# A change to a kernel

A Trainium2 kernel in raw Bass. Each change is traced through the code before it is run; then its result is given, and at the end why.

## The inputs

From the reference program:

~~~python
D_MODEL = 1024
BATCH = 1
SEQ = 512
DEPTH = 1
DEC_BATCH = 8
DEC_SEQ = 8
PAST_LEN = 256
PAGE_SIZE = 128
N_HEADS = 8
N_KV = 2
GROUP = N_HEADS // N_KV
HEAD_DIM = 64
ATTN_W = N_HEADS * HEAD_DIM
KV_W = N_KV * HEAD_DIM
CMP_LEN = 32
CMP_STRIDE = 16
SEL_LEN = 64
N_SEL = 8
WINDOW = 512
Q_BLOCK = 128
FORCE_BONUS = 1000.0
CONV_CH = D_MODEL // 2
CONV_WIDTH = 31
D_FF = 2816
FFN_CONV_WIDTH = 3
IN_W = ATTN_W + 6 * KV_W + 3 * N_HEADS + 2 * CONV_CH + 2 * D_MODEL
EPS = 1e-6
NEG = -1e30
TINY = 1e-30
kernel_name = "nsa_conformer_gated_hybrid_step"
~~~

The reference program's inputs, by name, type and shape:

~~~text
x_prompt: float32 [1, 512, 1024]
x_sample: float32 [8, 8, 1024]
cache_kv: float32 [1, 20, 128, 4, 2, 64]
state_kv_win: float32 [1, 8, 256, 2, 2, 64]
state_conv: float32 [1, 8, 30, 512]
state_ffn: float32 [1, 8, 2, 5632]
page_table: int32 [8, 2]
norm_mix_pre: float32 [1, 1024]
norm_mix_post: float32 [1, 1024]
norm_ffn_pre: float32 [1, 1024]
norm_ffn_post: float32 [1, 1024]
w_in: float32 [1, 1024, 4376]
w_phi_k: float32 [1, 2048, 64]
b_phi_k: float32 [1, 64]
w_phi_v: float32 [1, 2048, 64]
b_phi_v: float32 [1, 64]
w_attn_out: float32 [1, 512, 1024]
conv_w: float32 [1, 31, 512]
conv_b: float32 [1, 512]
conv_ln_g: float32 [1, 512]
conv_ln_b: float32 [1, 512]
w_conv_out: float32 [1, 512, 1024]
w_out: float32 [1, 1024, 1024]
w_up: float32 [1, 1024, 5632]
ffn_conv_w: float32 [1, 3, 5632]
ffn_conv_b: float32 [1, 5632]
w_down: float32 [1, 2816, 1024]
~~~

## The kernel

This version passes the check below. Parts that the changes do not touch are left out, as marked.

~~~python
from contextlib import ExitStack
import concourse.bass as bass
from concourse import mybir
F32 = mybir.dt.float32
F32R = mybir.dt.float32r
BF16 = mybir.dt.bfloat16
I32 = mybir.dt.int32
ALU = mybir.AluOpType
ACT = mybir.ActivationFunctionType
AX = mybir.AxisListType
P = 128
D = 1024
KT = D // P
SEQ = 512
DB, DT = 8, 8
NS = DB * DT
NT = SEQ + NS
TT = 5
HALF = NT // 2
PAST = 256
PAGE = 128
NPG = DB * PAST // PAGE
HEADS, KVH, G, HD = 8, 2, 4, 64
CL, CS = 32, 16
NCP = (SEQ - CL) // CS + 1
NCS = (PAST + DT - CL) // CS + 1
CC_T = SEQ + DB * PAST
NCALL = (CC_T - CL) // CS + 1
CH = 512
CT = CH // P
CW = 31
HIST = CW - 1
SB_S = HIST + DT
EXT = HIST + SEQ + DB * SB_S
FF = 2816
FT = FF // P
FW = 3
UEXT = 2 + SEQ + DB * (2 + DT)
CEXT = UEXT - 2
EPS = 1e-6
NEG = -1e30
TINY = 1e-30
OFF_KV = 512
OFF_GATE = OFF_KV + 6 * 128
OFF_GLU = OFF_GATE + 24
OFF_MRG = OFF_GLU + 2 * CH
IN_W = OFF_MRG + 2 * D
ROWS = [P] * 4 + [NS]
P_FW = 0
P_CW = P_FW + FW * 2 * FT
P_FB = P_CW + CW * CT
P_CB = P_FB + 2 * FT
P_GPRE = P_CB + CT
P_GFFN = P_GPRE + KT
P_LNG = P_GFFN + KT
P_LNB = P_LNG + CT
P_ALL = P_LNB + CT
S_GLU = 0
S_KV = S_GLU + 2 * CT
S_Q = S_KV + 6
S_GATE = S_Q + 4
S_G1 = S_GATE + 1
S_G0 = S_G1 + KT
S_MRG = S_G0 + KT
S_OUT = S_MRG + KT
S_UP = S_OUT + KT
S_DOWN = S_UP + 2 * FT
S_END = S_DOWN + FT
KV_SLOT = (2, 3, 0, 4, 1, 5)
S_CMP_K = S_KV + 1
S_CST = S_KV + 5
S_CMP_V = S_Q + 1
S_TOK = S_Q
S_GTOK = S_G1 + 1
S_GSEL = S_G1 + 3
S_VC = S_G1 + 5
LN_MEAN, LN_XC, LN_SQ, LN_VAR, LN_TAKE = (13, 29), (14, 30), (15, 31), (45, 47), (46, 48)
SEQ_GROUPS = [(0, 3), (3, 3), (6, 2)]
AHEAD = 1
def slot_dmas(s):
    if S_Q <= s < S_GATE:
        return 2
    if S_MRG <= s < S_OUT:
        return 3
    return 1
def raw_value(s):
    return 16 * sum(slot_dmas(x) for x in range(s % 2, s + 1, 2))
UNITS = [(4 + hf, 0, g, c) for hf in range(2) for c in (0, 1, 2) for g in range(KVH)]
UNITS += [(i, r, g, c) for i in (3, 2, 1, 0) for r in range(G) for c in (1, 2) for g in range(KVH)]
NU = len(UNITS)
NPAIR = NU // 2
LAST = [max(n for n, u in enumerate(UNITS) if u[0] == q) for q in range(6)]
LN_ADD = (4, 6, 8, 36, 38, 40)
LN_ROOT, LN_NORM, LN_SWISH = NU, NU, NU + 6
FIRST = [min(n for n, u in enumerate(UNITS) if u[0] == q) for q in range(6)]
def tap_plan():
    plan, done = [], [0, 0, 0]
    for s in range(S_G0):
        new = list(done)
        for _ in range(4):
            ready = [c for c in range(3) if s >= 2 * (c + 1) and new[c] < CW]
            if ready:
                new[min(ready, key=lambda c: new[c])] += 1
        plan.append([(c, done[c], new[c]) for c in range(3)])
        done = new
    assert done == [CW] * 3
    return plan
TAPS = tap_plan()
def place(q):
    return 5 - q if q < 4 else q - 4
FILL = [(2, 2)] * 6 + [(1, 1)] * 16 + [(2, 1), (2, 1), (2, 0)] * 2 + [(2, 2)] * 10 + [(4, 4), (2, 2), (2, 2)]
def fill_at(p, place):
    x = sum(a + b for a, b in FILL[:p])
    return (x, x + FILL[p][0]) if place == 0 else (x + FILL[p][0], x + sum(FILL[p]))
FILL_END = [min(p for p in range(len(FILL)) if fill_at(p, 1)[1] >= 8 * (j + 1)) for j in range(2 * KT)]
assert sum(a + b for a, b in FILL) == 16 * KT and len(FILL) == NPAIR + 3
assert all(fill_at(p, 1)[1] == 8 * (j + 1) for j, p in enumerate(FILL_END))
def width(n):
    q, _, _, c = UNITS[n]
    return (q + 1) * P if q < 4 else (DB * NCS if c == 0 else PAST + NS)
def build_layer(nc, x_prompt, x_sample, cache_kv, state_kv_win, state_conv, state_ffn, page_table,
# ... lines 122 to 127 left out
    with ctx:
        base = (nc.sbuf_base + 63) // 32 * 32
        def at(name, shape, dt, col):
            return nc.alloc_sbuf_tensor_at(name, shape, dt, offset=base + 4 * col)
        A = 0
        B = A + 2 * KT * NT
        C = B + 6 * 1024
        DD = C + 4 * NT
        E = DD + 6 * NT
        FV = E + TT * 768
        GK = FV + NPG * P
        H = GK + 2 * DB * PAST
        I = H + NPG * P
        J = I + 4096 + 2 * CC_T + 2 * 768
        K = J + CT * EXT + CT * NT + 8
# ... lines 143 to 149 left out
        qT = at("qT", [P, G, NT], F32, C)
# ... lines 151 to 173 left out
        sc = at("sc", [P, HEADS, NCP], F32, I + 9728)
# ... lines 175 to 213 left out
        used = [K]
        def small(name, shape, dt=F32):
            cols = 1
            for d in shape[1:]:
                cols *= d
            if dt == BF16:
                cols = (cols + 1) // 2
            t = at(name, shape, dt, used[0])
            used[0] += (cols + 7) // 8 * 8
            return t
# ... lines 224 to 231 left out
        cneg = small("cneg", [P, 4, NCP])
        c01 = small("c01", [P, 4, NCP])
        mean_w = small("mean_w", [P, P])
        par = small("par", [P, P_ALL])
        bphi = small("bphi", [P, 2])
        ss = small("ss", [P, TT])
        ssh = small("ssh", [P, 2, TT])
        rstd = small("rstd", [P, TT])
        nmax = small("nmax", [P, NU])
        esum = small("esum", [P, NU])
        rinv = small("rinv", [P, NU])
        gtok = small("gtok", [P, TT, 24])
        gsel4 = small("gsel4", [P, 2, 6, G])
        gsel = small("gsel", [P, 2, 6])
        kcmp = small("kcmp", [P, NCP + DB * NCS])
        vcmpT = small("vcmpT", [P, NCP + DB * NCS])
        vcp = small("vcp", [NCP, P])
        vcs = small("vcs", [DB * NCS, P])
        qs = small("qs", [P, 2, P])
        cmax = small("cmax", [P, HEADS])
        csum = small("csum", [P, HEADS])
        cgate = small("cgate", [P, HEADS])
        ptab = small("ptab", [1, NPG], I32)
        pT3 = at("pT3", [P, 512], F32, used[0])
        sfT = small("sfT", [P, 2 * FT, 2 * DB])
        pT_at = [pT[:, 0, :], pT[:, 1, :], pT[:, 2, :], pT3[:, :]]
        assert base + 4 * used[0] <= nc.sbuf_usable_end, (base + 4 * used[0], nc.sbuf_usable_end)
        ps = ctx.enter_context(nc.psum_tensor("ps", [P, 8, 512], F32))
        pf = ps[:, :, :].rearrange("p b n -> p (b n)")
        LO = 512 - HALF
        def pair(q, a=0, b=NT, m=P):
            return pf[0:m, 1024 * q + LO + a:1024 * q + LO + b]
        def sem(name):
            return ctx.enter_context(nc.semaphore(name))
        raw_in = [sem("raw_in0"), sem("raw_in1")]
        hi_done = sem("hi_done")
        lo_done = sem("lo_done")
        slot_used = sem("slot_used")
        par_in = sem("par_in")
        scv_in = sem("scv_in")
        x_in = [sem(f"x_in{i}") for i in range(TT)]
        ptab_in = sem("ptab_in")
        bphi_in = sem("bphi_in")
        page_in = [sem("page_in0"), sem("page_in1")]
        phi_in = sem("phi_in")
        pool_init = sem("pool_init")
        const_ok = sem("const_ok")
        par_t = sem("par_t")
        par_ok = sem("par_ok")
# ... lines 281 to 301 left out
        q_ok = sem("q_ok")
        gt_ok = sem("gt_ok")
        mid_t = sem("mid_t")
        gtok_ok = sem("gtok_ok")
        g1_ok = sem("g1_ok")
        g0_full = sem("g0_full")
        g0_ev = sem("g0_ev")
        ktok_t = sem("ktok_t")
        ktok_ok = sem("ktok_ok")
        cst_t = sem("cst_t")
        cst_ok = sem("cst_ok")
        cst_out = sem("cst_out")
        kv_out = sem("kv_out")
        win_out = sem("win_out")
        cmp_mm = sem("cmp_mm")
        cmp_part = sem("cmp_part")
        cmp_sum = sem("cmp_sum")
        cmp_ok = sem("cmp_ok")
        vc_t = sem("vc_t")
        vc_ok = sem("vc_ok")
        rsel_ok = sem("rsel_ok")
        gsel_mm = sem("gsel_mm")
        gsel_ok = sem("gsel_ok")
        qs_ok = sem("qs_ok")
        s_full = sem("s_full")
        nmax_ok = sem("nmax_ok")
        exp_ok = sem("exp_ok")
        rinv_ok = sem("rinv_ok")
        scaled = sem("scaled")
        pt_full = sem("pt_full")
        pt_part = sem("pt_part")
        pt_ok = sem("pt_ok")
        pt_odd = sem("pt_odd")
        pt_half = sem("pt_half")
        pv_done = sem("pv_done")
        cs_half = sem("cs_half")
        cs_full = sem("cs_full")
        cs_step = sem("cs_step")
        ce_in = sem("ce_in")
        ce_ok = sem("ce_ok")
        pc_ok = sem("pc_ok")
        pct_full = sem("pct_full")
        pct_ok = sem("pct_ok")
        oh_ok = sem("oh_ok")
        ol_ok = sem("ol_ok")
        ln_mean = sem("ln_mean")
        ln_sum = sem("ln_sum")
        ln_xc = sem("ln_xc")
        ln_sq = sem("ln_sq")
        ln_var = sem("ln_var")
        ln_step = sem("ln_step")
        ln_rs = sem("ln_rs")
        ln_xn = sem("ln_xn")
        silu_ok = sem("silu_ok")
# ... lines 356 to 422 left out
        def out_w(st):
            if st < 2:
                b = (S_OUT + st) % 2
                return wh[:, b, :], wl[:, b, :]
            if st < 4:
                return wo1[:, st - 2, 0, :], wo1[:, st - 2, 1, :]
            if st < 6:
                return wo2[:, st - 4, 0, :], wo2[:, st - 4, 1, :]
            return wo3[:, st - 6, :], wo3[:, 2, :] if st == 6 else wo4[:, :]
        def out_ps(i):
            q = 1024 * (i if i < 4 else 2)
            return pf[0:ROWS[i], q:q + D]
        def z2_ps(i):
            q = 1024 * (0, 1, 3, 1, 3)[i]
            return pf[:, q:q + KT * ROWS[i]].rearrange("p (k t) -> p k t", t=ROWS[i])
        def z2_piece(n):
            i, a, b, h, c0 = ((0, 0, P, 0, 0), (1, 0, P, 0, P), (2, 0, 32, 0, 2 * P), (2, 32, P, 1, 0),
                              (3, 0, P, 1, 96), (4, 0, NS, 1, 96 + P))[n]
            return i, z2_ps(i)[:, :, a:b], z2[:, h, 0, :, c0:c0 + b - a], z2[:, h, 1, :, c0:c0 + b - a]
        def tap(c, l, part):
            w = par[:, P_CW + l * CT + c:P_CW + l * CT + c + 1]
            if part == 0:
                return w, ext[:, c, l:l + SEQ], yc[:, c, 0:SEQ]
            return (w, ext[:, c, HIST + SEQ:EXT].rearrange("p (b t) -> p b t", t=SB_S)[:, :, l:l + DT],
                    yc[:, c, SEQ:NT].rearrange("p (b t) -> p b t", t=DT))
# ... lines 448 to 453 left out
            def ring_free(s):
                sp.wait_ge(hi_done, s - 1)
                sp.wait_ge(lo_done, s - 1)
            def col_tile(s, v, c0, n=P):
                if s >= 2:
                    ring_free(s)
                dst = rawk[:, s % 2] if n == P else raw[:, s % 2, 0:KT * n].rearrange("p (k n) -> p k n", n=n)
                sp.dma_start(dst, v[:, :, c0:c0 + n]).then_inc(raw_in[s % 2], 16)
# ... lines 462 to 510 left out
        def _(pool):
            pool.sem_inc(h_mul, AHEAD)
            pool.dma_start(ptab[:, :], page_table.rearrange("b j -> (b j)").unsqueeze(0)).then_inc(ptab_in, 16)
            init = [0]
            def fill(t, v):
                pool.wait_ge(pool_init, init[0])
                nc.gpsimd.memset(t, v).then_inc(pool_init, 1)
                init[0] += 1
            def select(t, op, fillv, b0, pattern, cm):
                pool.wait_ge(pool_init, init[0])
                nc.gpsimd.affine_select(out=t, in_=t, compare_op=op, fill=fillv, base=b0, pattern=pattern,
                                        channel_multiplier=cm).then_inc(pool_init, 1)
                init[0] += 1
            fill(ident[:, :], 0.0)
            select(ident[:, :], ALU.not_equal, 1.0, 0, [[-1, P]], 1)
            pool.wait_ge(pool_init, init[0])
            nc.gpsimd.tensor_copy(identb[:, :], ident[:, :]).then_inc(const_ok, 1)
            pool.wait_ge(ptab_in, 16)
            def load_page(n):
                if n >= 2:
                    pool.wait_ge(past_t, n - 1)
                    pool.wait_ge(vcopy, 2 * (n - 1))
                pg = pool.value_load(ptab[0:1, n:n + 1], min_val=0, max_val=cache_kv.shape[1] - 1)
                pool.dma_start(page[:, n % 2, 0:512], cache_v[bass.ds(pg, 1)].rearrange("a t n -> (a t) n"))\
                    .then_inc(page_in[n % 2], 16)
                pool.dma_start(page[:, n % 2, 512:768], swin_v[n]).then_inc(page_in[n % 2], 16)
# ... lines 537 to 539 left out
            select(causal[:, :], ALU.is_ge, NEG, 0, [[-1, P]], 1)
            fill(rowsel[:, :, :], 1.0)
            for g in range(KVH):
                select(rowsel[g * HD:(g + 1) * HD, :, :].rearrange("k h p -> k (h p)"), ALU.is_equal, 0.0, 0,
                       [[-DT, DB], [0, G], [-1, DT]], 1)
            fill(newmask[:, :], 0.0)
            for g in range(KVH):
                rows = slice(g * HD, (g + 1) * HD)
                select(newmask[rows, :], ALU.is_ge, NEG, 0, [[-1, NS]], 1)
                select(newmask[rows, :], ALU.is_ge, NEG, DT - 1, [[DT, DB], [0, DT]], -1)
            fill(cmpmask[:, :], 0.0)
            for g in range(KVH):
                rows = slice(g * HD, (g + 1) * HD)
                select(cmpmask[rows, :], ALU.is_ge, NEG, 0, [[-DT, DB], [0, NCS]], 1)
                select(cmpmask[rows, :], ALU.is_ge, NEG, DT - 1, [[DT, DB], [0, NCS]], -1)
            fill(rselT[:, :], 1.0)
            select(rselT[:, :], ALU.is_equal, 0.0, 0, [[0, 4], [-1, G], [0, DT]], 1)
            fill(cneg[:, :, :], 0.0)
            select(cneg[:, :, :], ALU.is_ge, NEG, 1 - CL, [[P, 4], [-CS, NCP]], 1)
            fill(c01[:, :, :], 1.0)
            select(c01[:, :, :], ALU.is_ge, 0.0, 1 - CL, [[P, 4], [-CS, NCP]], 1)
            pool.wait_ge(pool_init, init[0])
            nc.gpsimd.memset(mean_w[:, :], 1.0 / CH).then_inc(const_ok, 1)
            for j, w in enumerate((w_phi_k, w_phi_v)):
                v = w[0].rearrange("(f t h) e -> h f t e", f=2, h=HD)
                for g in range(KVH):
                    for f in range(2):
                        pool.dma_start(phi[g * HD:(g + 1) * HD, j, :, f ^ g, :], v[:, f]).then_inc(phi_in, 16)
            for g in range(KVH):
                for q, b in enumerate((b_phi_k, b_phi_v)):
                    pool.dma_start(bphi[g * HD:(g + 1) * HD, q:q + 1], b[0].unsqueeze(1)).then_inc(bphi_in, 16)
            for n in range(NPG):
                pool.wait_ge(page_in[n % 2], 32 * (n // 2 + 1))
                nc.gpsimd.tensor_copy(vsel[:, n, :], page[:, n % 2, 384:512]).then_inc(vcopy, 1)
                nc.gpsimd.tensor_copy(vwin[:, n, :], page[:, n % 2, 640:768]).then_inc(vcopy, 1)
                if n + 2 < NPG:
                    load_page(n + 2)
            pool.dma_start(wins_v[:, 0:PAST, :], state_kv_win[0].rearrange("b t a g h -> b t (a g h)"))\
                .then_inc(win_out, 16)
            for j in range(2):
# ... lines 580 to 589 left out
            for n, (q, r, g, c) in enumerate(UNITS):
# ... lines 591 to 595 left out
                if n in LN_ADD:
# ... lines 597 to 607 left out
                    nc.gpsimd.tensor_tensor(lnv[:, :], src[:, 0, :] if j % 3 == 0 else lnv[:, :], src[:, j % 3 + 1, :],
                                            ALU.add).then_inc(ln_sum, 1)
            pool.wait_ge(c_step, 2 * CT)
            pool.wait_ge(m_attn, 1)
# ... lines 612 to 646 left out
        def _(act):
# ... lines 648 to 658 left out
            def hi(s):
                act.wait_ge(raw_in[s % 2], raw_value(s))
                if s >= 2:
                    act.wait_ge(slot_used, s - 1)
                n = KT * 24 if s == S_GATE else 1024
                nc.scalar.copy(wh[:, s % 2, 0:n], raw[:, s % 2, 0:n]).then_inc(hi_done, 1)
            for t in range(TT + 1):
                if t < TT:
# ... lines 667 to 679 left out
            act.wait_ge(par_ok, 2)
            act.wait_ge(sq_done, TT)
            for k in range(KT):
                act.wait_ge(z_full, k + 1)
                nc.scalar.activation(zh[:, k, :], pf[:, 1024 * (k % 4):1024 * (k % 4) + NT], ACT.Copy,
                                     scale=par[:, P_GPRE + k:P_GPRE + k + 1]).then_inc(zhi_ok, 1)
            def cmp_bias(j):
                dst = (kcmp, vcmpT)[j]
                act.wait_ge(cmp_sum, 2 * (j + 1))
                for g in range(KVH):
                    rows = slice(g * HD, (g + 1) * HD)
                    nc.scalar.activation(dst[rows, 0:NCP], ps[rows, 4 + g, 0:NCP], ACT.Identity,
                                         bias=bphi[rows, j:j + 1]).then_inc(cmp_ok, 1)
                    c0, nb = SEQ // CS, PAST // CS
                    nc.scalar.activation(
                        dst[rows, NCP:].rearrange("p (b n) -> p b n", n=NCS),
                        ps[rows, 4 + g, c0:c0 + DB * nb].rearrange("p (b n) -> p b n", b=DB)[:, :, 0:NCS],
                        ACT.Identity, bias=bphi[rows, j:j + 1]).then_inc(cmp_ok, 1)
            def cmp_halves(j):
                act.wait_ge(cmp_mm, 2 * (j + 1))
                if j == 0:
                    act.wait_ge(vcopy, 2 * NPG)
                else:
                    act.wait_ge(cst_out, 16 * (1 + DB))
                for g in range(KVH):
                    nc.scalar.copy(ctmp[:, g, :], ps[:, 4 + g, 0:CC_T // CS]).then_inc(cmp_part, 1)
            def state_rows_out():
                act.wait_ge(vcopy, 2 * NPG)
                act.wait_ge(cst_t, 1)
                nc.scalar.copy(cst[96:96 + HIST, 2, :], ps[0:HIST, 5, :]).then_inc(cst_ok, 1)
                for q, (_, nb) in enumerate(SEQ_GROUPS):
                    act.wait_ge(cst_t, q + 2)
                    nc.scalar.copy(cst[0:nb * SB_S, q, :], ps[0:nb * SB_S, (6, 7, 4)[q], :]).then_inc(cst_ok, 1)
                act.wait_ge(cst_ok, 4)
                act.dma_start(conv_prompt[0, 0], cst[96:96 + HIST, 2, :]).then_inc(cst_out, 16)
                for b in range(DB):
                    r0 = (b % 3) * SB_S + DT
                    act.dma_start(conv_sample[0, b], cst[r0:r0 + HIST, b // 3, :]).then_inc(cst_out, 16)
            def kv_rows(i):
                act.wait_ge(ktok_t, i + 1)
                b0 = 6 * 512
                nc.scalar.copy(ktok[0:ROWS[i], i, :], pf[0:ROWS[i], b0:b0 + 768]).then_inc(ktok_ok, 1)
            def kv_rows_out(i):
                act.wait_ge(ktok_ok, i + 1)
                act.dma_start(kvp_v[i * P:(i + 1) * P, :], ktok[:, i, 0:512]).then_inc(kv_out, 16)
                act.dma_start(winp_v[i * P:(i + 1) * P, :], ktok[:, i, 512:768]).then_inc(kv_out, 16)
# ... lines 726 to 742 left out
            def cmp_exp(i):
                act.wait_ge(ce_in, i + 1)
                if i >= 1:
                    act.wait_ge(pc_ok, i)
                nc.scalar.activation(se[:, :, :], sc[:, :, :], ACT.Exp).then_inc(ce_ok, 1)
            def past(n):
                act.wait_ge(past_t, n + 1)
                bk = 4 + n % 4
                a0 = (SEQ + n * P) // CS
                for j in range(2):
                    nc.scalar.copy(cc[:, j, :, a0:a0 + P // CS],
                                          ps[:, bk, j * P:(j + 1) * P].rearrange("p (a s) -> p s a", s=CS))\
                        .then_inc(past_ev, 1)
                nc.scalar.copy(kpast[:, :, n * P:(n + 1) * P],
                                      ps[:, bk, 256:512].rearrange("p (j t) -> p j t", j=2)).then_inc(past_ev, 1)
            for s in range(S_G0):
# ... lines 759 to 767 left out
                elif s < S_Q:
                    nc.scalar.copy(kvT[:, KV_SLOT[s - S_KV], :], pair(e % 2)).then_inc(kv_ok, 1)
                elif s < S_GATE:
                    nc.scalar.mul(qT[:, s - S_Q, :], pair(e % 2), HD ** -0.5).then_inc(q_ok, 1)
                elif s == S_GATE:
                    act.wait_ge(ktok_t, TT)
# ... lines 774 to 797 left out
                if s == S_GATE:
                    act.wait_ge(q_ok, G)
                    nc.scalar.copy(qs[:, :, :].rearrange("p h (b r t) -> p (h b) r t", r=G, t=DT),
                                   qT[:, :, SEQ:NT].rearrange("p r (b t) -> p b r t", t=DT)).then_inc(qs_ok, 1)
                if s == S_GTOK:
                    act.wait_ge(mid_t, 1)
                    nc.scalar.copy(gtok[:, 0:4, :], ps[:, 5, 0:96].rearrange("p (i c) -> p i c", c=24))\
                        .then_inc(gtok_ok, 1)
                    nc.scalar.copy(gtok[0:NS, 4, :], ps[0:NS, 5, 96:120]).then_inc(gtok_ok, 1)
                if s == S_VC:
                    act.wait_ge(vc_t, 1)
                    nc.scalar.copy(vcp[:, :], ps[0:NCP, 6, 256:256 + P]).then_inc(vc_ok, 1)
                    nc.scalar.copy(vcs[:, :], ps[0:DB * NCS, 6, 384:384 + P]).then_inc(vc_ok, 1)
            def gate_out(j):
                t = j // 2
# ... lines 813 to 820 left out
                else:
                    act.wait_ge(pv_done, LAST[5] + 1)
                nc.scalar.copy(g0_at[t][:, (j % 2) * HALF:(j % 2 + 1) * HALF], ps[:, 3, 0:HALF]).then_inc(g0_ev, 1)
            act.wait_ge(cst_out, 16 * (1 + DB))
            act.wait_ge(conv_3, CW - 1)
            for n in range(NU + 7):
                if n < NU:
# ... lines 828 to 830 left out
                    nc.scalar.activation(probs_at[n % 4][:, 0:width(n)], ps[:, n % 3, 0:width(n)], ACT.Exp,
                                         bias=nmax[:, n:n + 1], accum_out=esum[:, n:n + 1]).then_inc(exp_ok, 1)
                m = n - 4
                if 0 <= m < NU and m % 2:
# ... lines 835 to 838 left out
                    if q < 4:
                        nc.scalar.copy(pT_at[m % 4][:, 0:width(m)], ps[:, 4 + m % 2, 0:width(m)]).then_inc(pt_odd, 1)
                    elif c == 0:
                        nc.scalar.copy(pT_at[m % 4][0:DB * NCS, 0:P], ps[0:DB * NCS, 4 + m % 2, 0:P])\
                            .then_inc(pt_odd, 1)
                    else:
                        nc.scalar.copy(pT_at[m % 4][:, 0:PAST], ps[:, 4 + m % 2, 0:PAST]).then_inc(pt_half, 1)
                        nc.scalar.copy(pT_at[m % 4][0:NS, PAST:PAST + P], ps[0:NS, 4 + m % 2, PAST:PAST + P])\
                            .then_inc(pt_odd, 1)
# ... lines 848 to 890 left out
            def gate_0(m):
                if m >= 2:
                    act.wait_ge(m_sum, m - 1)
                nc.scalar.activation(ms[:, m % 2, 0, :], g0_at[m], ACT.Sigmoid).then_inc(m_sig, 1)
# ... lines 895 to 901 left out
            for st in range(2, 8):
                s = S_OUT + st
                act.wait_ge(raw_in[s % 2], raw_value(s))
                act.wait_ge(slot_used, S_MRG)
                nc.scalar.copy(out_w(st)[0], raw[:, s % 2, :]).then_inc(hi_done, 1)
            def square(i, half, s_end, junk_i, done):
                if half == 1:
                    act.wait_ge(d_tile, i + 1)
                else:
                    act.wait_ge(slot_used, s_end)
                m = ROWS[i]
                nc.scalar.activation(junk_i[0:m], ps[0:m, (half * TT + i) % 8, :], ACT.Square,
                                     accum_out=ssh[0:m, half, i:i + 1]).then_inc(done, 1)
            def square_out(i):
                act.wait_ge(o_tile, i + 1)
                m = ROWS[i]
                nc.scalar.activation(hb[0:m, i, :], out_ps(i), ACT.Square, accum_out=ss[0:m, i:i + 1]).then_inc(o_sq, 1)
            def root_out(i):
                act.wait_ge(rs2_step, 2 * i + 2)
                m = ROWS[i]
                nc.scalar.activation(rstd[0:m, i:i + 1], ss[0:m, i:i + 1], ACT.Sqrt).then_inc(rs2, 1)
            def square_x1(i):
                act.wait_ge(x1_ok, i + 1)
                m = ROWS[i]
                nc.scalar.activation(hb[0:m, i, :], x1[0:m, i, :], ACT.Square,
                                     accum_out=ss[0:m, i:i + 1]).then_inc(sq3, 1)
            def root_x1(i):
                act.wait_ge(rs3_step, 2 * i + 2)
                m = ROWS[i]
                nc.scalar.activation(rstd[0:m, i:i + 1], ss[0:m, i:i + 1], ACT.Sqrt).then_inc(rs3, 1)
            def z2_high(n):
                i, src, high, _ = z2_piece(n)
                act.wait_ge(z2_full, i + 1)
                if n < 3:
                    act.wait_ge(slot_used, S_OUT + 4)
                else:
                    act.wait_ge(o_tile, TT)
                if n == 3:
                    act.wait_ge(z2_ok, 3)
                nc.scalar.copy(high, src).then_inc(z2_hi, 1)
            for t in range(6):
                if t < 3:
# ... lines 944 to 966 left out
            with act.Fori(0, FT) as i:
                for j in range(2):
                    b = (S_UP + j) % 2
                    act.wait_ge(raw_in[b], 16 * i + raw_value(S_UP + j + 2))
                    act.wait_ge(slot_used, 2 * i + (S_UP + j + 1))
                    nc.scalar.copy(wh[:, b, :], raw[:, b, :]).then_inc(hi_done, 1)
                    act.wait_ge(cv_step, 6 * i + AHEAD)
                    nc.scalar.copy(u[:, j, 2:2 + SEQ], pair(j, 0, SEQ)).then_inc(u_ev[j], 1)
                    nc.scalar.copy(u[:, j, 2 + SEQ:UEXT].rearrange("p (b t) -> p b t", t=DT + 2)[:, :, 2:DT + 2],
                                   pair(j, SEQ, NT).rearrange("p (b t) -> p b t", t=DT)).then_inc(u_ev[j], 1)
                act.wait_ge(cv_step, 6 * i + 3 + AHEAD)
                nc.scalar.activation(cv[:, 0, :], cv[:, 0, :], ACT.Gelu_apprx_tanh).then_inc(act_ok, 1)
            for kc in range(FT // 2):
                hi(S_DOWN + kc + 2)
                for q in range(2 * kc, min(2 * kc + 2, 11)):
                    act.wait_ge(ul_t, q + 1)
                    nc.scalar.copy(ustage[:, q * 512:(q + 1) * 512], ps[0:18, 5 + q % 3, :]).then_inc(ul_ev, 1)
            act.wait_ge(ffn_out, 32)
            act.wait_ge(gp2_in, 16)
            def root4(i):
                act.wait_ge(rs4_step, 2 * i + 2)
                m = ROWS[i]
                nc.scalar.activation(rstd[0:m, i:i + 1], ss[0:m, i:i + 1], ACT.Sqrt).then_inc(rs4, 1)
# ... lines 990 to 1001 left out
        def _(dve):
            def lo(s):
                dve.wait_ge(hi_done, s + 1)
                n = KT * 24 if s == S_GATE else 1024
                nc.vector.tensor_tensor(wl[:, s % 2, 0:n], raw[:, s % 2, 0:n], wh[:, s % 2, 0:n].bitcast(F32),
                                        ALU.subtract).then_inc(lo_done, 1)
# ... lines 1008 to 1040 left out
            def conv_taps(done, tiles, l0, l1):
                for l in range(l0, l1):
                    for part in range(2):
                        for n, c in enumerate(tiles):
                            w, src, dst = tap(c, l, part)
                            if l == 0:
                                if part == 0 and n == 0:
                                    dve.wait_ge(hist_ok, 2 * CT)
                                    dve.wait_ge(ext0, 1)
                                    dve.wait_ge(glu_p, tiles[-1] + 1)
                                    dve.wait_ge(glu_ok, tiles[-1] + 1)
                                nc.vector.tensor_scalar(dst, src, w, par[:, P_CB + c:P_CB + c + 1], ALU.mult,
                                                        ALU.add).then_inc(done, 1)
                            else:
                                dve.wait_ge(done, (2 * (l - 1) + part) * len(tiles) + n + 1)
                                nc.vector.scalar_tensor_tensor(dst, src, w, dst, ALU.mult, ALU.add)\
                                    .then_inc(done, 1)
            cstep = [0]
            def link(ins):
                cstep[0] += 1
                ins.then_inc(cs_step, 1)
                dve.wait_ge(cs_step, cstep[0])
            def cmp_soft(i):
                dve.wait_ge(cs_full, i + 1)
                link(nc.vector.tensor_tensor(
                    sc[:, :, :], ps[:, 7, 0:HEADS * 32].rearrange("p (h n) -> p h n", n=32)[:, :, 0:NCP],
                    cneg[:, 3 - i, :].unsqueeze(1).broadcast_to([P, HEADS, NCP]), ALU.add))
                link(nc.vector.tensor_reduce(cmax[:, :], sc[:, :, :], AX.X, ALU.max))
                nc.vector.tensor_tensor(sc[:, :, :], sc[:, :, :],
                                        cmax[:, :].unsqueeze(2).broadcast_to([P, HEADS, NCP]),
                                        ALU.subtract).then_inc(ce_in, 1)
            def cmp_norm(i):
                dve.wait_ge(ce_ok, i + 1)
                if i >= 1:
                    dve.wait_ge(pct_full, 2 * i)
                link(nc.vector.tensor_tensor(se[:, :, :], se[:, :, :],
                                             c01[:, 3 - i, :].unsqueeze(1).broadcast_to([P, HEADS, NCP]), ALU.mult))
                link(nc.vector.tensor_reduce(csum[:, :], se[:, :, :], AX.X, ALU.add))
                link(nc.vector.tensor_scalar(csum[:, :], csum[:, :], TINY, None, ALU.max))
                link(nc.vector.reciprocal(csum[:, :], csum[:, :]))
                link(nc.vector.tensor_tensor(cgate[:, :], csum[:, :], gtok[:, 3 - i, 0:HEADS], ALU.mult))
                nc.vector.tensor_tensor(sm[:, :, :], se[:, :, :],
                                        cgate[:, :].unsqueeze(2).broadcast_to([P, HEADS, NCP]),
                                        ALU.mult).then_inc(pc_ok, 1)
            def cmp_turn(i, hf):
                dve.wait_ge(pct_full, 2 * i + hf + 1)
                if i >= 2:
                    dve.wait_ge(pv_done, LAST[3 - (i - 2)] + 1)
                nc.vector.tensor_copy(pcT[:, i % 2, 4 * hf:4 * hf + 4, :].rearrange("p h t -> p (h t)"),
                                      ps[0:NCP, 7, :]).then_inc(pct_ok, 1)
            for s in range(S_G0):
                if s < S_G0 - 1:
# ... lines 1093 to 1108 left out
                if s == S_GSEL:
# ... lines 1110 to 1112 left out
                    for hf in range(2):
                        nc.vector.tensor_tensor(
                            gsel4[:, hf], ps[:, 5, 128 + 32 * hf:128 + 32 * hf + 24].rearrange("p (c r) -> p c r", r=G),
                            rsel[:, :].unsqueeze(1).broadcast_to([P, 6, G]), ALU.mult).then_inc(rsel_ok, 1)
                    dve.wait_ge(rsel_ok, 3)
                    nc.vector.tensor_reduce(gsel[:, :, :].rearrange("p h c -> p (h c)"),
# ... lines 1119 to 1224 left out
            def gained(i, half, sq, out, gain, done):
                dve.wait_ge(sq, half * TT + i + 1)
                m = ROWS[i]
                cols = slice(half * 512, (half + 1) * 512)
                nc.vector.tensor_tensor(out[0:m, i, cols], ps[0:m, (half * TT + i) % 8, :], gain[0:m, cols],
                                        ALU.mult).then_inc(done, 1)
            def first_half(sq, pre):
                dve.wait_ge(sq, TT)
                nc.vector.tensor_scalar(ssh[:, 0, 0:4], ssh[:, 0, 0:4], 1.0 / D, EPS, ALU.mult, ALU.add)\
                    .then_inc(pre, 1)
                nc.vector.tensor_scalar(ssh[0:NS, 0, 4:5], ssh[0:NS, 0, 4:5], 1.0 / D, EPS, ALU.mult, ALU.add)\
                    .then_inc(pre, 1)
            def mean_square(i, sq, pre, step):
                m = ROWS[i]
                dve.wait_ge(sq, TT + i + 1)
                dve.wait_ge(pre, 2)
                nc.vector.scalar_tensor_tensor(ss[0:m, i:i + 1], ssh[0:m, 1, i:i + 1], 1.0 / D, ssh[0:m, 0, i:i + 1],
                                               ALU.mult, ALU.add).then_inc(step, 1)
                dve.wait_ge(step, 2 * i + 1)
                nc.vector.reciprocal(ss[0:m, i:i + 1], ss[0:m, i:i + 1]).then_inc(step, 1)
            def add_normed(i, src, rs, ev, ok):
                m = ROWS[i]
                dve.wait_ge(rs, i + 1)
                dve.wait_ge(ev, TT + i + 1)
                nc.vector.scalar_tensor_tensor(x1[0:m, i, :], src[0:m, i, :], rstd[0:m, i:i + 1], x1[0:m, i, :],
                                               ALU.mult, ALU.add).then_inc(ok, 1)
            def scaled_out(i):
                dve.wait_ge(o_sq, i + 1)
                m = ROWS[i]
                nc.vector.tensor_scalar(ss[0:m, i:i + 1], ss[0:m, i:i + 1], 1.0 / D, EPS, ALU.mult, ALU.add)\
                    .then_inc(rs2_step, 1)
                dve.wait_ge(rs2_step, 2 * i + 1)
                nc.vector.reciprocal(ss[0:m, i:i + 1], ss[0:m, i:i + 1]).then_inc(rs2_step, 1)
                nc.vector.tensor_tensor(hb[0:m, i, :], out_ps(i), gpost[0:m, :], ALU.mult).then_inc(o_ev, 1)
            def add_out(i):
                dve.wait_ge(rs2, i + 1)
                dve.wait_ge(o_ev, i + 1)
                m = ROWS[i]
                nc.vector.scalar_tensor_tensor(x1[0:m, i, :], hb[0:m, i, :], rstd[0:m, i:i + 1], x1[0:m, i, :],
                                               ALU.mult, ALU.add).then_inc(x1_ok, 1)
            def mean_x1(i):
                dve.wait_ge(sq3, i + 1)
                m = ROWS[i]
                nc.vector.tensor_scalar(ss[0:m, i:i + 1], ss[0:m, i:i + 1], 1.0 / D, EPS, ALU.mult, ALU.add)\
                    .then_inc(rs3_step, 1)
                dve.wait_ge(rs3_step, 2 * i + 1)
                nc.vector.reciprocal(ss[0:m, i:i + 1], ss[0:m, i:i + 1]).then_inc(rs3_step, 1)
            def norm_x1(i):
                dve.wait_ge(rs3, i + 1)
                m = ROWS[i]
                nc.vector.scalar_tensor_tensor(hb[0:m, i, :], x1[0:m, i, :], rstd[0:m, i:i + 1], gffn[0:m, :],
                                               ALU.mult, ALU.mult).then_inc(xn2, 1)
            def z2_low(n):
                _, src, high, low = z2_piece(n)
                dve.wait_ge(z2_hi, n + 1)
                nc.vector.tensor_tensor(low, src, high.bitcast(F32), ALU.subtract).then_inc(z2_ok, 1)
# ... lines 1281 to 1312 left out
            with dve.Fori(0, FT) as i:
                for j in range(2):
# ... lines 1315 to 1333 left out
                    nc.vector.tensor_scalar(cv[:, j, :], u[:, j, 0:CEXT], par[:, bass.ds(t + P_FW, 1)],
                                            par[:, bass.ds(t + P_FB, 1)], ALU.mult, ALU.add).then_inc(cv_step, 1)
                    for l in (1, 2):
                        dve.wait_ge(cv_step, 6 * i + 3 * j + l + AHEAD)
                        nc.vector.scalar_tensor_tensor(cv[:, j, :], u[:, j, l:l + CEXT],
                                                       par[:, bass.ds(t + P_FW + l * 2 * FT, 1)],
                                                       cv[:, j, :], ALU.mult, ALU.add).then_inc(cv_step, 1)
                dve.wait_ge(h_mul, 2 * i + 2 + AHEAD)
                nc.vector.tensor_scalar(hh[:, bass.ds(i, 1), :], hs[:, :].unsqueeze(1), 1.0, None, ALU.mult)\
# ... lines 1343 to 1362 left out
        def _(pe):
            def three(out, a, b, start, stop):
                (ah, al), (bh, bl) = a, b
                nc.tensor.matmul(out, ah, bh, start=start, stop=False)
                nc.tensor.matmul(out, ah, bl, start=False, stop=False)
                return nc.tensor.matmul(out, al, bh, start=False, stop=stop)
            def tile(q, slot, k0, kn, src, m=P, view=None, halves=(0, 1)):
# ... lines 1370 to 1381 left out
                return last
            pe.wait_ge(const_ok, 1)
            pe.wait_ge(par_in, 16 * 9)
            nc.tensor.transpose(ps[:, 6, 0:P], par_raw[:, 0, :], ident[:, :])
# ... lines 1386 to 1388 left out
            def turn_x(src, full, taken):
                for k in range(KT):
                    if k == 3:
                        pe.wait_ge(par_ok, 2)
                    if k >= 4:
                        pe.wait_ge(taken, k - 3)
                    for i in range(TT):
                        c0 = 1024 * (k % 4) + i * P
                        mm = nc.tensor.transpose(pf[:, c0:c0 + ROWS[i]], src[0:ROWS[i], i, k * P:(k + 1) * P],
                                                 ident[0:ROWS[i], 0:ROWS[i]])
                    mm.then_inc(full, 1)
                pe.wait_ge(taken, KT)
# ... lines 1401 to 1408 left out
            def past(n):
                pe.wait_ge(page_in[n % 2], 32 * (n // 2 + 1))
                if n == 0:
                    pe.wait_ge(hist_ok, 2 * CT)
                    pe.wait_ge(par_ok, 2)
                if n >= 4:
                    pe.wait_ge(past_ev, 3 * (n - 3))
                for j, c0 in enumerate((0, 128, 256, 512)):
                    mm = nc.tensor.transpose(ps[:, 4 + n % 4, j * P:(j + 1) * P], page[:, n % 2, c0:c0 + P],
                                             ident[:, :])
                mm.then_inc(past_t, 1)
# ... lines 1420 to 1434 left out
            def cmp_join(j):
                pe.wait_ge(cmp_part, 2 * (j + 1))
                for g in range(KVH):
                    for f in range(2):
                        h = f ^ g
                        mm = nc.tensor.matmul(ps[g * HD:(g + 1) * HD, 4 + g, 0:NCALL], ident[:, h * HD:(h + 1) * HD],
                                              ctmp[:, g, f:f + NCALL], start=(f == 0), stop=(f == 1))
                    mm.then_inc(cmp_sum, 1)
            def state_rows():
                pe.wait_ge(cmp_ok, 4)
                for c in range(CT):
                    mm = nc.tensor.transpose(ps[0:HIST, 5, c * P:(c + 1) * P], ext[:, c, SEQ:SEQ + HIST], ident[:, :])
                mm.then_inc(cst_t, 1)
                for q, (b0, nb) in enumerate(SEQ_GROUPS):
                    if q == 2:
                        pe.wait_ge(cmp_ok, 4)
                    for c in range(CT):
                        c0 = HIST + SEQ + b0 * SB_S
# ... lines 1453 to 1455 left out
            def kv_rows(i):
                if i == 0:
                    pe.wait_ge(kv_ok, 6)
                    pe.wait_ge(cst_ok, 4)
                else:
                    pe.wait_ge(ktok_ok, i)
                for j in range(6):
                    c0 = 6 * 512 + j * P
                    mm = nc.tensor.transpose(pf[0:ROWS[i], c0:c0 + P], kvT[:, KV_SLOT[j], i * P:i * P + ROWS[i]], ident[:, :])
                mm.then_inc(ktok_t, 1)
            def cmp_scores(i):
                q0 = (3 - i) * P
                if i == 0:
                    pe.wait_ge(cmp_ok, 8)
                else:
                    pe.wait_ge(pct_ok, 2 * i)
                if i in (1, 2):
                    pe.wait_ge(ln_xc, CT * i)
                if i == 3:
                    pe.wait_ge(ln_step, 2)
                for h in range(HEADS):
                    g, r = h // G, h % G
                    if h == G:
                        pe.wait_ge(cs_half, i + 1)
                    mm = nc.tensor.matmul(ps[:, 7, h * 32:h * 32 + NCP], qT[g * HD:(g + 1) * HD, r, q0:q0 + P],
                                          kcmp[g * HD:(g + 1) * HD, 0:NCP], start=True, stop=True)
                    if h == G - 1:
                        mm.then_inc(cs_half, 1)
                mm.then_inc(cs_full, 1)
            z = (zh, zl)
            for s in range(S_G0):
                pe.wait_ge(lo_done, s + 1)
                if s >= 2:
                    t = s - 2
                    if t < S_KV and t % 2 == 0:
                        pe.wait_ge(sg_ok, t // 2 + 1)
                    elif t < S_KV:
                        pe.wait_ge(glu_p, t // 2 + 1)
                        pe.wait_ge(glu_ok, t // 2 + 1)
                    elif t < S_Q:
                        pe.wait_ge(kv_ok, t - S_KV + 1)
                    elif t < S_GATE:
                        pe.wait_ge(q_ok, t - S_Q + 1)
                    elif t == S_GATE:
                        pe.wait_ge(gt_ok, 1)
                    else:
# ... lines 1502 to 1523 left out
                if s == S_GTOK:
                    pe.wait_ge(cmp_ok, 8)
                    pe.wait_ge(gt_ok, 1)
                    pe.wait_ge(ktok_ok, TT)
# ... lines 1528 to 1531 left out
                if s == S_GSEL:
                    pe.wait_ge(const_ok, 2)
                    pe.wait_ge(gtok_ok, 2)
                    nc.tensor.transpose(ps[:, 5, 256:256 + G], rselT[:, :], ident[0:G, 0:G])
# ... lines 1536 to 1539 left out
                if s == S_VC:
                    pe.wait_ge(cmp_ok, 8)
                    nc.tensor.transpose(ps[0:NCP, 6, 256:256 + P], vcmpT[:, 0:NCP], ident[:, :])
                    nc.tensor.transpose(ps[0:DB * NCS, 6, 384:384 + P], vcmpT[:, NCP:], ident[:, :]).then_inc(vc_t, 1)
            def gate(x0, x1):
                for x in range(x0, x1):
# ... lines 1546 to 1556 left out
            def cmp_turn(i, hf):
                if hf == 0:
                    pe.wait_ge(pc_ok, i + 1)
                else:
                    pe.wait_ge(pct_ok, 2 * i + 1)
                for h in range(4):
                    mm = nc.tensor.transpose(ps[0:NCP, 7, h * P:(h + 1) * P], sm[:, 4 * hf + h, :], ident[:, :])
                mm.then_inc(pct_full, 1)
            def scores(p):
# ... lines 1566 to 1583 left out
                if c == 0:
                    for rows, bk in heads:
                        nc.tensor.matmul(ps[:, bk, 0:w], qs[rows, hf, :], kcmp[rows, NCP:], start=True, stop=False)
                    for rows, bk in heads:
                        nc.tensor.matmul(ps[:, bk, 0:w], rowsel[rows, hf, :], cmpmask[rows, :], start=False,
                                         stop=True).then_inc(s_full, 1)
                    return
                for b in range(4):
# ... lines 1592 to 1704 left out
            def attn_out(m):
                s = S_MRG + m
                pe.wait_ge(lo_done, s + 1)
                if m >= 2:
                    pe.wait_ge(m_mul, 2 * m - 2)
                tile(2 * (m % 2), s % 2, 0, CT, (oh, ol)).then_inc(m_attn, 1)
            def conv_out(m):
                s = S_MRG + m
                tile(2 * (m % 2) + 1, s % 2, CT, CT, (ch, cl_at)).then_inc(slot_used, 1)
# ... lines 1714 to 1724 left out
                def tile_mm(half, kc, i):
                    s = s0 + half * (kn // 2) + kc
                    for kk in range(2):
                        k = 2 * kc + kk
                        mm = three(ps[0:ROWS[i], (half * TT + i) % 8, :],
                                   (lhs[0][:, k, i * P:i * P + ROWS[i]], lhs[1][:, k, i * P:i * P + ROWS[i]]),
                                   (whc[:, s % 2, kk, :], wlc[:, s % 2, kk, :]), k == 0, k == kn - 1)
                    return mm
# ... lines 1733 to 1755 left out
            pe.wait_ge(m_mul, 2 * KT - 2)
            def out_mm(i, kc, half, used=False):
                w = [v.rearrange("p (k n) -> p k n", n=512) for v in out_w(2 * kc + half)]
                for kk in range(2):
                    k = 2 * kc + kk
                    mm = three(out_ps(i)[:, half * 512:(half + 1) * 512],
                               (mh[:, k, i * P:i * P + ROWS[i]], ml[:, k, i * P:i * P + ROWS[i]]),
                               (w[0][:, kk, :], w[1][:, kk, :]), k == 0, k == KT - 1)
                    if used:
                        mm.then_inc(slot_used, 1)
                return mm
            def turn_z2(i):
                pe.wait_ge(xn2, i + 1)
                for k in range(KT):
                    mm = nc.tensor.transpose(z2_ps(i)[:, k, :], hb[0:ROWS[i], i, k * P:(k + 1) * P],
                                             ident[0:ROWS[i], 0:ROWS[i]])
                mm.then_inc(z2_full, 1)
# ... lines 1773 to 1821 left out
            def last_rows(half, kc):
                if half or kc > 5:
                    return
                pe.wait_ge(u_kept, 4 * FT)
                for q in range(2 * kc, min(2 * kc + 2, 11)):
                    if q >= 3:
                        pe.wait_ge(ul_ev, q - 2)
                    for t in range(4):
                        mm = nc.tensor.transpose(ps[0:18, 5 + q % 3, t * P:(t + 1) * P], ulast[:, 4 * q + t, :],
                                                 ident[:, :])
                    mm.then_inc(ul_t, 1)
# ... lines 1833 to 1835 left out
_INS = ["x_prompt", "x_sample", "cache_kv", "state_kv_win", "state_conv", "state_ffn", "page_table",
# ... lines 1837 to 1839 left out
_OUTS = [(1, SEQ, D), (DB, DT, D), (1, 1, SEQ, 4, KVH, HD), (1, DB, DT, 4, KVH, HD), (1, 1, SEQ, 2, KVH, HD),
         (1, DB, PAST + DT, 2, KVH, HD), (1, 1, HIST, CH), (1, DB, HIST, CH), (1, 1, FW - 1, 2 * FF),
         (1, DB, FW - 1, 2 * FF)]
def kernel(**inputs):
# ... lines 1844 to 1849 left out
    for name in _INS:
        a = _np.ascontiguousarray(inputs[name])
        arrays[f"in_{name}_dram"] = a
        args.append(nc.dram_tensor(f"in_{name}_dram", a.shape, _mybir.dt.from_np(a.dtype), kind="ExternalInput").ap())
    for i, shape in enumerate(_OUTS):
        args.append(nc.dram_tensor(f"out_{i}_dram", shape, _mybir.dt.float32, kind="ExternalOutput").ap())
# ... lines 1856 to 1859 left out
~~~

## The check

Each version is built for the chip and then run in the instruction-level simulator with its race detector on. The run must end, and the outputs must be finite and agree with the reference within bounds. A version can fail by a data race, a semaphore race, a deadlock, NaN or inf, wrong values, a read of memory that it has not written, or a refusal by the build. The simulator fills memory that was never written with NaN and refuses most reads of bytes that still belong to an earlier tile.

## Change 1, to the kernel above

~~~diff
--- before.py
+++ after.py
@@ -253,6 +253,7 @@
         cgate = small("cgate", [P, HEADS])
         ptab = small("ptab", [1, NPG], I32)
         pT3 = at("pT3", [P, 512], F32, used[0])
+        kblk = at("kblk", [P, KVH, 32], F32, used[0])
         sfT = small("sfT", [P, 2 * FT, 2 * DB])
         pT_at = [pT[:, 0, :], pT[:, 1, :], pT[:, 2, :], pT3[:, :]]
         assert base + 4 * used[0] <= nc.sbuf_usable_end, (base + 4 * used[0], nc.sbuf_usable_end)
@@ -317,6 +318,7 @@
         cmp_part = sem("cmp_part")
         cmp_sum = sem("cmp_sum")
         cmp_ok = sem("cmp_ok")
+        kblk_ok = sem("kblk_ok")
         vc_t = sem("vc_t")
         vc_ok = sem("vc_ok")
         rsel_ok = sem("rsel_ok")
@@ -334,7 +336,6 @@
         pt_odd = sem("pt_odd")
         pt_half = sem("pt_half")
         pv_done = sem("pv_done")
-        cs_half = sem("cs_half")
         cs_full = sem("cs_full")
         cs_step = sem("cs_step")
         ce_in = sem("ce_in")
@@ -558,6 +559,7 @@
             select(cneg[:, :, :], ALU.is_ge, NEG, 1 - CL, [[P, 4], [-CS, NCP]], 1)
             fill(c01[:, :, :], 1.0)
             select(c01[:, :, :], ALU.is_ge, 0.0, 1 - CL, [[P, 4], [-CS, NCP]], 1)
+            fill(kblk[:, :, :], 0.0)
             pool.wait_ge(pool_init, init[0])
             nc.gpsimd.memset(mean_w[:, :], 1.0 / CH).then_inc(const_ok, 1)
             for j, w in enumerate((w_phi_k, w_phi_v)):
@@ -695,6 +697,12 @@
                         dst[rows, NCP:].rearrange("p (b n) -> p b n", n=NCS),
                         ps[rows, 4 + g, c0:c0 + DB * nb].rearrange("p (b n) -> p b n", b=DB)[:, :, 0:NCS],
                         ACT.Identity, bias=bphi[rows, j:j + 1]).then_inc(cmp_ok, 1)
+                if j == 0:
+                    act.wait_ge(const_ok, 2)
+                    for g in range(KVH):
+                        rows = slice(g * HD, (g + 1) * HD)
+                        nc.scalar.activation(kblk[rows, g, 0:NCP], ps[rows, 4 + g, 0:NCP], ACT.Identity,
+                                             bias=bphi[rows, 0:1]).then_inc(kblk_ok, 1)
             def cmp_halves(j):
                 act.wait_ge(cmp_mm, 2 * (j + 1))
                 if j == 0:
@@ -1063,8 +1071,9 @@
             def cmp_soft(i):
                 dve.wait_ge(cs_full, i + 1)
                 link(nc.vector.tensor_tensor(
-                    sc[:, :, :], ps[:, 7, 0:HEADS * 32].rearrange("p (h n) -> p h n", n=32)[:, :, 0:NCP],
-                    cneg[:, 3 - i, :].unsqueeze(1).broadcast_to([P, HEADS, NCP]), ALU.add))
+                    sc[:, :, :].rearrange("p (g r) n -> p g r n", g=KVH),
+                    ps[:, 7, 0:HEADS * 32].rearrange("p (r g n) -> p g r n", r=G, n=32)[:, :, :, 0:NCP],
+                    cneg[:, 3 - i, :].unsqueeze(1).unsqueeze(1).broadcast_to([P, KVH, G, NCP]), ALU.add))
                 link(nc.vector.tensor_reduce(cmax[:, :], sc[:, :, :], AX.X, ALU.max))
                 nc.vector.tensor_tensor(sc[:, :, :], sc[:, :, :],
                                         cmax[:, :].unsqueeze(2).broadcast_to([P, HEADS, NCP]),
@@ -1473,14 +1482,10 @@
                     pe.wait_ge(ln_xc, CT * i)
                 if i == 3:
                     pe.wait_ge(ln_step, 2)
-                for h in range(HEADS):
-                    g, r = h // G, h % G
-                    if h == G:
-                        pe.wait_ge(cs_half, i + 1)
-                    mm = nc.tensor.matmul(ps[:, 7, h * 32:h * 32 + NCP], qT[g * HD:(g + 1) * HD, r, q0:q0 + P],
-                                          kcmp[g * HD:(g + 1) * HD, 0:NCP], start=True, stop=True)
-                    if h == G - 1:
-                        mm.then_inc(cs_half, 1)
+                pe.wait_ge(kblk_ok, 2)
+                for r in range(G):
+                    mm = nc.tensor.matmul(ps[:, 7, r * 64:(r + 1) * 64], qT[:, r, q0:q0 + P],
+                                          kblk[:, :, :].rearrange("p g n -> p (g n)"), start=True, stop=True)
                 mm.then_inc(cs_full, 1)
             z = (zh, zl)
             for s in range(S_G0):
~~~

### Trace

1. The diff, hunk by hunk.
 - `kblk` is placed with `at(..., used[0])`, [P, 2, 32] F32, 64 columns, between `pT3` and `sfT`.
 - Semaphore `kblk_ok` is added and `cs_half` is removed.
 - Pool gains `fill(kblk[:, :, :], 0.0)` before the `mean_w` memset.
 - ACT `cmp_bias(0)` gains a wait on `const_ok` 2 and two activations from PSUM banks 4 and 5 into `kblk`, each raising `kblk_ok`.
 - DVE `cmp_soft` reads bank 7 in (r g n) order instead of (h n).
 - PE `cmp_scores` waits `kblk_ok` 2 and runs four matmuls, K=128 and N=64, instead of eight with K=64 and N=31.

2. Fill and const wait. `fill` waits on the previous `pool_init` value and increments it. The following `pool.wait_ge(pool_init, init[0])` covers the new fill, and only then does the `mean_w` memset raise `const_ok` to 2. ACT waits for `const_ok` 2 before writing `kblk`. The zeros have landed before the ACT writes, so that pair is ordered. Does the new wait close a cycle? Pool reaches this memset before its page-copy loop, and `cmp_halves(0)` already needed `vcopy` 2*NPG from that loop. No cycle arises.

3. Contents of `kblk`. g=0 writes rows 0:64, block 0, columns 0:31. g=1 writes rows 64:128, block 1, columns 0:31. The off-diagonal blocks and column 31 of each block are zero from the fill. The bias is `bphi[rows, 0:1]`, as for `kcmp`. The activation reads PSUM and writes SBUF in fp32, which is legal for ScalarE. Before any other writer interferes, the matrix is block diagonal as intended.

4. Bank 7 layout. For r, columns r*64 to r*64+63 hold g=0 in the first 32 and g=1 in the next 32. r=0 covers 0:64 and r=3 covers 192:256. `"p (r g n) -> p g r n"` with r=4, n=32 gives g=2, and head h=g*4+r reads column r*64+g*32. `sc` split as (g r) puts it at h. Both shapes are [P, 2, 4, 31], and the `cneg` broadcast has the same shape. One input is PSUM and the other SBUF. Each operand has three free dimensions. The mapping is correct at h=0 (column 0), h=4 (column 32) and h=7 (column 224).

5. Removed `cs_half`. It separated the row tile of partitions 0:64 from that of 64:128, both writing bank 7. The Trainium skill's PSUM page says different row tiles may not write one bank at the same time. The new matmuls all span 128 rows, so that conflict is gone. Each writes its own 64 columns with `start=True`; clearing another finished group's bits leaves its data alone. No printed wait on `cs_half` is left over.

6. New reads of banks 4 and 5. The fourth `cmp_ok` is raised before the two `kblk` activations. `state_rows` waits `cmp_ok` 4, then writes `ps[0:30, 5, :]` and, at q=2, `ps[0:76, 4, :]`. Could the bank 4 write meet `ps[0:64, 4, 0:31]` still being read? Bank 5 is read on rows 64:128, other quadrants than rows 0:30. For bank 4, PE may also have waited on later ACT products such as `lo_done` after `hi_done`, depending on which slot calls `cmp_bias(0)`. Those dispatch lines (774 to 797) are left out. This remains a possible race, not a shown one.

7. Who else owns the bytes of `kblk`? `pT3 = at("pT3", [P, 512], F32, used[0])` does not advance `used`, nor does the `kblk` line. So `kblk` is exactly columns 0:64 of `pT3`, and `sfT` begins there too. Space is unchanged. Is `pT3` written while `kblk` is still needed?

8. Writers of `pT3`: `pT_at[3]`, used when m % 4 == 3. `UNITS` starts (4,0,0,0), (4,0,1,0), (4,0,0,1), (4,0,1,1). For m=3, q=4 and c=1, so at n=7 ACT executes `nc.scalar.copy(pT_at[m % 4][:, 0:PAST], ps[:, 4 + m % 2, 0:PAST])`. That covers all 128 partitions and columns 0:256, hence the whole of `kblk`. m=7, m=11 and later ones of that residue write there again.

9. Readers of `kblk`: `cmp_scores(i)` for i = 0 to 3. For i=0 the printed waits are `cmp_ok` 8 and `kblk_ok` 2, and it may run before n=7. For i=1 it waits `ln_xc` 4 and for i=2 `ln_xc` 8; `LN_XC` is (14, 30). For i=3 it waits `ln_step` 2, with `LN_VAR` and `LN_TAKE` starting at 45 and 46. Their consumers are prompt tiles 2, 1 and 0, whose units start at 28, 44 and 60. These calls therefore belong to the unit loop, well after m=3.

10. Does anything restore `kblk`? The fill runs once, and the activations run only in `cmp_bias(0)`. `kblk_ok` stays at 2, so the wait passes immediately. At i=1, 2 and 3 the bytes of `kblk` hold transposed probabilities in place of compressed keys. These are finite softmax values, so there is no NaN. The old code read `kcmp`, which had its own `small` allocation. On a chip `sm`, `pcT` and the compressed attention of 384 prompt rows would follow from the wrong scores.

11. Could this be reported as a race first? The m=3 copy is read by the PE's value matmul before `cmp_scores(1)`, which orders it in the PE's queue. A later copy (m=11 or 15) races only if the call lies between that unit's transposes and its value matmuls. The call sites are in lines 1592 to 1704, left out. The m=15 copy, for instance, waits for transposes that may follow the call. Such a race is possible, while the overwrite holds on any schedule.

12. Weighing. The fill, the activations, the bank 7 layout and the dropped `cs_half` hold. The certain fault is that `kblk` shares `pT3`'s columns and is overwritten at m=3, before three of its four uses. Possible faults are a race on those bytes at a later residue-3 unit and the bank 4 read of step 6. The forecast is wrong values, with a data race as the nearest alternative.

Verdict before the run: it gives wrong values (chance of passing: 3 in 100).

### Result

The version failed with a data race.

~~~text
PsumBankConflict: PSUM bank conflict (core 0): PE WRITE(ps) and the earlier Activation READ(ps) both use PSUM bank 4, partitions 0-31, and nothing orders them: the earlier instruction is Activation instruction #114 and engine PE is only synchronized with Activation instructions through #113.
Prior Instruction I-1382 : ACT Activation wait:S[const_ok]>=2 out=[dt.float32@kblk_156_set:[[64, 64], [1, 31]]] in=[dt.float32@ps_set+2048:[[4096, 64], [1, 31]], dt.float32@bphi_136_set:[[2, 64], [1, 1]], 1, 0] func=ActivationFunctionType.Identity  update:S[kblk_ok]++1
Current Instruction I-4848 :  PE Matmult wait:S[cmp_ok]>=4 out=[dt.float32@ps_set+2048:[[4096, 76], [1, 128]]] in=[dt.float32@ident_124_set:[[128, 128], [1, 128]], dt.float32@ext_82_set+770:[[3384, 128], [1, 76]]] start_tensor_calc=True stop_tensor_calc=True is_transpose=True tile_size=(128, 128) tile_position=(0, 0) 
~~~

## Trying a fix

Step 6 found this fault as a possibility: Activation #114, the `kblk` read of bank 4, is unordered with PE's 76-row transpose, whose `cmp_ok` 4 covers only #113. Steps 7 to 10 name the hidden fault, `kblk` inside `pT3`. A repair needs a `kblk_ok` wait and columns outside `pT3`.

~~~diff
--- before.py
+++ after.py
@@ -254,5 +254,5 @@
         ptab = small("ptab", [1, NPG], I32)
         pT3 = at("pT3", [P, 512], F32, used[0])
-        kblk = at("kblk", [P, KVH, 32], F32, used[0])
+        kblk = at("kblk", [P, KVH, 32], F32, used[0] + 512)
         sfT = small("sfT", [P, 2 * FT, 2 * DB])
         pT_at = [pT[:, 0, :], pT[:, 1, :], pT[:, 2, :], pT3[:, :]]
@@ -1452,4 +1452,5 @@
             def state_rows():
                 pe.wait_ge(cmp_ok, 4)
+                pe.wait_ge(kblk_ok, 2)
                 for c in range(CT):
                     mm = nc.tensor.transpose(ps[0:HIST, 5, c * P:(c + 1) * P], ext[:, c, SEQ:SEQ + HIST], ident[:, :])
~~~

`kblk_ok` 2 puts both new PSUM reads before `state_rows`; they wait only on `const_ok`, so no cycle shows. `sfT` spans 44*16 = 704 columns and `pT3` the first 512, so `kblk` at 512 to 575 escapes the probability copies and adds no space. The main risk is an unseen early writer of `sfT`'s tail; it likely starts after the last use of `pT3`, hence after `cmp_scores(3)`. Left-out call sites keep some doubt. Chance of passing: 85 in 100.

The patched version passed the check.

The pass confirms that the two hunks together meet the check; neither was run alone, and nothing was run on a chip. The patch cures the bank 4 race. Its wait also holds back the transposes into banks 5, 6 and 7, so their overlap with the `kblk` reads is given up; the same wait under `if q == 2:` would order the bank 4 pair. The forecast's claim about writers of `sfT` is a guess at left-out lines.

## Why change 1 failed

The deciding rule, in the message and the Trainium skill's PSUM page, is that two engines' accesses to one bank and quadrant must be ordered. In the passing kernel the `cmp_ok` wait sufficed, because no ACT read of bank 4 followed the fourth increment in `cmp_bias(0)`.

A chip could meet this fault: that page reports `PSUM_COLLISION` and wrong reads when such accesses overlap. Whether they would overlap here was not tested; 12 transposes into banks 5, 6 and 7 come first.

The trace in hindsight. Step 6 found the exact pair, then left it as "a possible race, not a shown one", assuming that some other wait, "such as `lo_done`", might cover the late read. Nothing printed supplied one: `kblk_ok` was waited for only in the printed `cmp_scores`, so the new reads fell outside the handshake.

Step 12 then put first the overwrite, which step 11 had said holds "on any schedule". It comes later: `state_rows` belongs to the projection phase, the m=3 copy to the unit loop. A missing edge is also certain for a checker of ordering, whatever the timing, so "possible" ranked it wrongly.

Steps 7 to 9 recount correctly. That second fault was not run, since the check stopped earlier. The patched version lacks it: `used[0] + 512` starts just past `pT3`. The new place still lies inside the 704 columns of `sfT`, and that version passed.

To carry over. When a change adds a PSUM access after the increment that tells another engine the bank is free, look up every wait on that semaphore and check whether any access that follows it touches the same bank and quadrant with no other wait to order the two. Rank a missing order met early in the run above a wrong value that appears later.
